# A change to a kernel

A Trainium2 kernel in raw Bass. Each change is traced through the code before it is run; then its result is given, and at the end why.

## The inputs

From the reference program:

~~~python
D_MODEL = 1024
BATCH = 1
SEQ = 512
DEPTH = 1
GRID_W = 64
CTX_LEN = 256
D_FF = 2816
MACARON_WEIGHT = 0.5
S5_WIDTH = 512
S5_GROUP = 16
S5_GROUPS = S5_WIDTH // S5_GROUP
S5_STATE = 64
GLA_HEADS = 4
GLA_DK = 64
GLA_DV = 128
GLA_KEY = GLA_HEADS * GLA_DK
GLA_VAL = GLA_HEADS * GLA_DV
GLA_GATE_RANK = 16
GLA_GATE_NORM = 16.0
GLA_CHUNK = 64
N_DIR = 2
N_BRANCH = 2
N_MOD = 9
RMS_EPS = 1e-6
D_IN = S5_WIDTH + 2 * GLA_KEY + 2 * GLA_VAL + N_DIR * GLA_GATE_RANK + N_BRANCH * D_MODEL
kernel_name = 'hybrid_s5_gla_macaron_dit_layer'
f32 = jnp.float32
~~~

The reference program's inputs, by name, type and shape:

~~~text
x: float32 [1, 512, 1024]
c: float32 [1, 1024]
ctx: float32 [1, 256, 1024]
c_ctx: float32 [1024]
ada_w: float32 [1, 1024, 9216]
ada_b: float32 [1, 9216]
ffn1_norm: float32 [1, 1024]
ffn1_w_gate: float32 [1, 1024, 2816]
ffn1_w_up: float32 [1, 1024, 2816]
ffn1_w_down: float32 [1, 2816, 1024]
mix_norm: float32 [1, 1024]
w_in: float32 [1, 1024, 4128]
s5_lambda_re: float32 [1, 2, 32, 64]
s5_lambda_im: float32 [1, 2, 32, 64]
s5_log_dt: float32 [1, 2, 32]
s5_b_re: float32 [1, 2, 32, 64, 16]
s5_b_im: float32 [1, 2, 32, 64, 16]
s5_c_re: float32 [1, 2, 32, 16, 64]
s5_c_im: float32 [1, 2, 32, 16, 64]
s5_d: float32 [1, 512]
s5_glu_w: float32 [1, 512, 512]
s5_glu_b: float32 [1, 512]
s5_out: float32 [1, 512, 1024]
gla_gate_up: float32 [1, 2, 16, 256]
gla_gate_b: float32 [1, 2, 256]
gla_norm: float32 [1, 512]
gla_out: float32 [1, 512, 1024]
w_o: float32 [1, 1024, 1024]
ffn2_norm: float32 [1, 1024]
ffn2_w_gate: float32 [1, 1024, 2816]
ffn2_w_up: float32 [1, 1024, 2816]
ffn2_w_down: float32 [1, 2816, 1024]
final_norm: float32 [1024]
~~~

## The kernel

This version passes the check below. Parts that the changes do not touch are left out, as marked.

~~~python
from contextlib import ExitStack
import math
import numpy as np
import concourse.bass as bass
from concourse import mybir
F32 = mybir.dt.float32
F32R = mybir.dt.float32r
I32 = mybir.dt.int32
ALU = mybir.AluOpType
ACT = mybir.ActivationFunctionType
AX = mybir.AxisListType
P = 128
D = 1024
KD = D // P
FF = 2816
NL, NC = 512, 256
NT = NL + NC
# ... lines 18 to 22 left out
CH = 8
NCH = NT // CH
# ... lines 25 to 34 left out
SEG = 4
NSEG = FF // P // SEG
TAIL = FF // P - NSEG * SEG
SLOTS = 4
USEG = 2 * SEG + 4
FFN_UNITS = NSEG * USEG + 2 * TAIL + 4
class Seg:
    def __init__(self, jobs, tiles, side, late=False):
        self.jobs, self.step = jobs, 2 if side else 1
# ... lines 44 to 49 left out
    def down(self, k):
        return self.jobs + self.down0 + k
# ... lines 52 to 55 left out
        self.reps, self.tiles, self.side, self.segs, self.units, self.jobs = reps, tiles, side, segs, units, jobs
# ... lines 57 to 59 left out
def _parts(spec):
    parts, segs, units, jobs = [], 0, 0, 0
    for reps, tiles, side, late in spec:
        p = Part(reps, tiles, side, late, segs, units, jobs)
        parts.append(p)
        segs, units, jobs = segs + reps, units + reps * p.useg, jobs + reps * p.jseg
    return parts, jobs
# ... lines 67 to 73 stand in the diff
ADA_MIX = 7
# ... lines 75 to 77 left out
def ada_added(g, k):
    return sum(KD * ada_vecs(q) for q in range(ADA_START, g)) + k * ada_vecs(g)
# ... lines 80 to 83 left out
UNIT, JOB = {}, {}
# ... lines 85 to 100 left out
_number(JOB, [("vec", 1), ("x", KD), ("row1", 1), ("lam", 1), ("spread", 1), ("col1", 1), ("row0", 1), ("col0", 1), ("skip", 1),
              ("ffn1", FFN1_JOBS), ("norm1", 0), ("q0", 1), ("q1", 1), ("glr", 1), ("k", 2), ("z0", 1), ("z1", 1),
              ("v", 4), ("u0", 1), ("vt", 6), ("gla", GLA_JOBS), ("chunks", 32), ("gb", 8), ("ga", 8), ("merge", len(MERGE_ORDER)),
# ... lines 104 to 109 stand in the diff
    n = JOB["gla"]
# ... lines 111 to 113 left out
    assert n == JOB["chunks"]
# ... lines 115 to 120 left out
    for _ in range(_count):
# ... lines 122 to 124 left out
    for name, count, jobs in (("k", 2, JOB["k"]), ("q0", 1, JOB["q0"]), ("glr", 1, JOB["glr"]), ("q1", 1, JOB["q1"]), ("v", 4, JOB["v"]),
                              ("gb", 8, JOB["gb"]), ("ga", 8, JOB["ga"]), ("wo", 4, JOB["wo"])):
# ... lines 127 to 149 left out
def build(nc, a, out):
# ... lines 151 to 157 left out
    def place(name, shape, dt, at=None):
        size = int(np.prod(shape[1:])) * 4
        off = top[0] if at is None else at
        t = nc.alloc_sbuf_tensor_at(name, shape, dt, offset=off)
        if at is None:
            top[0] += (size + 63) // 64 * 64
        assert off + size <= nc.sbuf_usable_end, (name, off + size)
        return t
    KB = 1024
    w_raw = place("w_raw", [P, SLOTS, 1024], F32)
    w_hi_at = top[0]
    w_hi = place("w_hi", [P, SLOTS, 1024], F32R)
    w_lo_at = top[0]
    w_lo = place("w_lo", [P, SLOTS, 1024], F32R)
    h_at = top[0]
    h_hi = place("h_hi", [P, KD, NT], F32R)
    h_lo = place("h_lo", [P, KD, NT], F32R)
# ... lines 175 to 179 left out
    mod = place("mod", [P, NADA, 2], F32)
# ... lines 181 to 194 left out
    act_hi = place("act_hi", [P, SEG, NT], F32R)
    act_lo = place("act_lo", [P, SEG, NT], F32R)
    silu = place("silu", [P, 2, NT], F32)
# ... lines 198 to 200 left out
    s5_at = top[0] - 2 * NT * 4
    ada_at = (nc.sbuf_usable_end - 4 * (ADA_RING + 2) * D) // 64 * 64
# ... lines 203 to 302 left out
    s5t = place("s5t", [P, 16, DG], F32, at=s5t_at)
# ... lines 304 to 314 stand in the diff
        return ps[:, 5 + 2 * c, 0:int(np.prod(shape))].rearrange("p (k g) -> p k g", g=DG)
    def turned(c):
        return (lat, ctx_)[c % 2](MJ["yt", c // 2])
    def both(j, n):
        return ps[:, 2 * (j % 4):2 * (j % 4) + 2, 0:n]
    def ada_cols(j, c0=0):
# ... lines 321 to 326 left out
    HALF = [slice(0, NL // 2), slice(NL // 2, NL)]
# ... lines 328 to 345 left out
    with ExitStack() as es:
        def sem(name):
            return es.enter_context(nc.semaphore(name))
        job_done = sem("job_done")
        slot_read = [sem(f"slot_read{s}") for s in range(4)]
# ... lines 351 to 357 stand in the diff
        acc_ok = sem("acc_ok")
# ... lines 359 to 385 left out
        hb_ok = sem("hb_ok")
# ... lines 387 to 398 left out
        h_ok = sem("h_ok")
# ... lines 400 to 406 stand in the diff
        c_out = [sem("c_out0"), sem("c_out1")]
# ... lines 408 to 410 left out
        x_spilled = sem("x_spilled")
# ... lines 412 to 418 stand in the diff
        yl_ok = sem("yl_ok")
        glu_sig = sem("glu_sig")
# ... lines 421 to 429 stand in the diff
# ... lines 430 to 443 left out
# ... lines 444 to 449 stand in the diff
                eng.wait_ge(slot_read[j % 4], j // 4)
        def was_read(eng, j):
# ... lines 452 to 457 stand in the diff
# ... lines 458 to 462 left out
        def _(sp):
            def unit(n, src, view):
                s = n % 4 if isinstance(n, int) else None
                sp.wait_ge(w_split, n + 1)
                sp.dma_start(view, src).then_inc(w_here[s], 16)
            def raw(s, k, c):
                return w_raw[:, s, 0:k * c].rearrange("p (k c) -> p k c", k=k)
# ... lines 470 to 496 left out
            def ffn(first, pre, parts, with_ada):
                wg, wu, wd = (a[f"{pre}_{w}"][0] for w in ("w_gate", "w_up", "w_down"))
                gu_src = [w.rearrange("(k p) c -> p k c", p=P) for w in (wg, wu)]
                wd_src = wd.rearrange("(k p) c -> p k c", p=P)
                def seg(part, i):
                    tiles = part.tiles
                    u0 = first + part.units
                    n = i * part.useg + u0
                    f0 = part.segs * SEG
                    if part.side:
                        s5_batch(i)
                    for v in range(2 * tiles):
                        if with_ada and part.segs + i == 0 and v < 2:
                            continue
                        s = (u0 + v) % 4
                        sp.wait_ge(w_split, n + (v + 1))
                        sp.dma_start(raw(s, KD, P), gu_src[v % 2][:, :, bass.ds(i * (SEG * P) + (f0 + v // 2) * P, P)])\
                            .then_inc(w_here[s], 16)
                        if with_ada and part.segs + i == 0:
                            for k in ((), (), (), (0, 1), (), (), (), (2, 3, 4))[v]:
                                ada_tile(ADA_START, k, k < ADA_RING)
                        if not with_ada and part.segs + i == 0:
                            for k in ((0,), (1,), (), (), (), (), (), (2, 3, 4))[v]:
                                ada_tile(ADA_MIX + 1, k)
                    for v in range(4):
                        if part.segs + i == 0:
                            for k in ((), (5, 6), (7,), ())[v]:
                                ada_tile(ADA_START if with_ada else ADA_MIX + 1, k)
                        s = (u0 + 2 * tiles + v) % 4
                        sp.wait_ge(w_split, n + (2 * tiles + v + 1))
                        sp.dma_start(raw(s, tiles, 256), wd_src[:, bass.ds(i * SEG + f0, tiles), 256 * v:256 * v + 256])\
                            .then_inc(w_here[s], 16)
                for part in parts:
                    for i in range(part.reps):
                        seg(part, i)
# ... lines 532 to 602 left out
            for q in range(8):
                n = UNIT["wo"] + q
                unit(n, w_o[:, :, P * q:P * q + P], raw(n % 4, KD, P))
                for k in ((0,), (1,), (), (), (2,), (3,), (4,), (5, 6, 7))[q]:
                    ada_tile(ADA_MIX, k, k < ADA_RING)
                if q == 3:
                    for c in range(4):
# ... lines 610 to 615 stand in the diff
                    sp.dma_start(out[0, P * t:P * t + P, c], out_sb[:, t, c]).then_inc(out_done, 16)
            sp.wait_ge(out_done, 16 * 8)
        @block.gpsimd
        def _(pool):
            pool.sem_inc(w_split, 4)
# ... lines 621 to 627 left out
            def parts(s, cols, made):
# ... lines 629 to 631 left out
                pool.tensor_tensor(w_lo[:, s, 0:cols], w_raw[:, s, 0:cols], w_hi[:, s, 0:cols].bitcast(F32),
                                   ALU.subtract).then_inc(w_split, 1)
            def split(n, cols):
                pool.wait_ge(w_here[n % 4], 16 * (n // 4 + 1))
                is_done(pool, last_user(n - 4))
                parts(n % 4, cols, n + 1)
            def ffn(units, jobs, parts_, fresh):
                def seg(part, i):
                    js = Seg(jobs + part.jobs, part.tiles, part.side)
                    for v in range(part.useg):
                        n = units + part.units + v
                        pool.wait_ge(w_here[n % 4], i * (4 * part.useg) + 16 * (n // 4 + 1))
                        if fresh and n < 4:
                            is_done(pool, JOB["row1"])
                        else:
                            user = js.gu(v - 4) if v >= 4 else js.jobs - KD + 2 * v + 1
# ... lines 648 to 654 stand in the diff
                        seg(part, i)
            ffn(UNIT["ffn1"], JOB["ffn1"], PARTS1, True)
            n = UNIT["q0"]
            while n < UNIT["ffn2"]:
# ... lines 659 to 661 left out
                if n == UNIT["k"] + 1:
# ... lines 663 to 670 left out
                    pool.affine_select(out=tri[:, 1, :], in_=tri[:, 1, :], compare_op=ALU.is_ge, fill=0.0, base=0,
# ... lines 672 to 677 stand in the diff
                last = None
                first = True
                for n, term in enumerate(terms):
                    if len(term) == 2:
                        pe.wait_ge(*term)
                        continue
                    sh, sl, moving = term
# ... lines 685 to 811 left out
                def part(v, k, c):
                    wh, wl = wv((units + v) % 4, KD, P)
                    for r, (st, h) in enumerate(((wl, h_hi), (wh, h_lo), (wh, h_hi))):
                        last = pe.matmul(lat(jobs + v)[:, c], st[:, k, :], h[:, k, c], start=(k == 0 and r == 0),
                                         stop=(k == KD - 1 and r == 2))
                    if k == KD - 1 and c is HALF[1]:
                        last.then_inc(job_done, 1)
# ... lines 819 to 835 left out
            def ffn(units, jobs, parts, n, norms, act_base):
                two = n == NT
                def seg(part, i):
# ... lines 839 to 859 left out
                    for v in range(joint, 2 * tiles):
# ... lines 861 to 865 left out
                        pe.wait_ge(w_split, un + (v + 5))
# ... lines 867 to 869 left out
                        wh, wl = wv(s, KD, P)
                        terms = []
                        for k in range(KD):
                            if v == 0 and part.segs == 0:
                                terms.append((h_ok, KD * norms + k + 1))
                            if two:
                                mv = [(h_hi[:, k, 384 * q:384 * q + 384], h_lo[:, k, 384 * q:384 * q + 384],
                                       (lat, ctx_)[q](j)[:, 0:384]) for q in range(2)]
                            else:
                                mv = [(h_hi[:, k, 0:NL], h_lo[:, k, 0:NL], lat(j))]
                            terms.append((wh[:, k, :], wl[:, k, :], mv))
                        last = split_mm(terms)
                        if two and g and v == (1 if nth else 2 * tiles - 1):
# ... lines 883 to 888 stand in the diff
                        if part.side:
                            slot_free(js.side(v))
                            s5_side(i, v, js.side(v))
                    def down_step(e, k):
                        v, q = e // 2, e % 2
                        j = js.down(e)
                        if k == 0:
                            if q == 0:
                                pe.wait_ge(w_split, un + (2 * tiles + v + 5))
                            slot_free(j)
                        wh, wl = wv((u0 + 2 * tiles + v) % 4, tiles, 256)
# ... lines 900 to 1194 left out
            def out_job(q, j, c):
                n = UNIT["wo"] + q
                pe.wait_ge(w_split, n + 5)
# ... lines 1198 to 1204 left out
                split_mm(terms).then_inc(job_done, 1)
# ... lines 1206 to 1208 left out
            for q in range(4):
# ... lines 1210 to 1212 left out
                elif q == 1:
# ... lines 1214 to 1219 stand in the diff
                    transpose(ctx_(JOB["out"] + t)[:, P * k:P * k + P], xg[:, k, P * t:P * t + P])
            row_sums(JOB["norm3"], NL)
            for t in range(4):
# ... lines 1223 to 1228 left out
                last.then_inc(job_done, 1)
        @block.scalar
        def _(act):
            own = [0]
            def link(ins):
                own[0] += 1
                ins.then_inc(act_own, 1)
                act.wait_ge(act_own, own[0])
# ... lines 1237 to 1300 left out
            def norm(q, j, n):
                if q == 3:
                    act.activation(oms[:, 0:1], eps[:, :], ACT.Sqrt)
                for k in range(KD):
                    was_read(act, (JOB["wo"], JOB["norm3"] - KD)[q - 2] + k)
                    act.wait_ge(ssq_ok, KD * (q - 1) + k - 1)
                    act.activation(silu[:, k % 2, 0:n], x[:, k, 0:n], ACT.Square).then_inc(sq_ok, 1)
# ... lines 1308 to 1316 left out
                for k in range(KD):
                    act.wait_ge(xn_ok, KD * q + k + 1)
                    act.activation(h_hi[:, k, 0:n], gu[:, k % 2, 0:n], ACT.Identity, bias=mod[:, 24 * q + k, 0:1])\
                        .then_inc(h_hi_ok, 1)
            def ada_tile(g, k):
# ... lines 1322 to 1328 stand in the diff
                    for f in range(part.tiles):
                        jg, ju = js.gu(2 * f), js.gu(2 * f + 1)
                        dst, src = silu[:, f % 2, 0:n], lat(jg)
                        if n == NT:
                            dst, src = dst.rearrange("p (b c) -> p b c", b=2), both(jg, 384)
                        act.wait_ge(job_done, (jg + 1) + i * part.jseg)
                        act.activation(dst, src, ACT.Silu).then_inc(slot_read[jg % 4], 1)
# ... lines 1336 to 1338 left out
                        if part.side:
                            j = js.side(2 * f)
                            act.wait_ge(job_done, (j + 1) + i * part.jseg)
                            s5_side(i, f, j)
                            s5_out(i, f, (slot_read[j % 4], (j // 4 + 1) + i * (part.jseg // 4)))
                        dst, src = act_hi[:, f, 0:n], lat(ju)
                        if n == NT:
# ... lines 1346 to 1351 stand in the diff
                            act.wait_ge(k_ok, i * 2 + (f // 2 + 1))
# ... lines 1353 to 1356 left out
                for part in parts:
# ... lines 1358 to 1361 left out
            for k in range(KD):
                for c, v in ((slice(0, NL), 0), (slice(NL, NT), 1)):
                    ins = act.activation(h_hi[:, k, c], scaled[:, k, c], ACT.Identity, bias=mod[:, k, v:v + 1])
                ins.then_inc(h_hi_ok, 1)
# ... lines 1366 to 1538 left out
            def gated(c):
                act.wait_ge(ya_ok, c + 1)
                act.activation(ya_hi[:, c, :], lat(MJ["glu", c]), ACT.Copy).then_inc(yah_ok, 1)
# ... lines 1542 to 1578 left out
            for k in range(KD):
# ... lines 1580 to 1582 left out
                elif k == 4:
                    wo_square_b(3)
# ... lines 1585 to 1591 stand in the diff
                j = JOB["out"] + t
                is_done(act, j)
                act.activation(out_sb[:, t, 0:512], ctx_(j), ACT.Copy, scale=root[:, t:t + 1]).then_inc(out_low, 1)
        @block.vector
        def _(dve):
            own = [0]
            def link(ins):
                own[0] += 1
                ins.then_inc(dve_own, 1)
                dve.wait_ge(dve_own, own[0])
            TT, TS, STT = dve.tensor_tensor, dve.tensor_scalar, dve.scalar_tensor_tensor
# ... lines 1603 to 1606 left out
            dve.sem_inc(s5_in_used, 1)
            dve.sem_inc(b_out, 16)
            dve.sem_inc(k_out, 16)
# ... lines 1610 to 1738 left out
            def add_square(q, k, n):
                q = q - 1
                dve.wait_ge(sq_ok, KD * q + k + 1)
                if k == 0:
                    dve.tensor_copy(ssq[:, 0:n], silu[:, 0, 0:n]).then_inc(ssq_ok, 1)
                else:
                    dve.wait_ge(ssq_ok, KD * q + k)
                    TT(ssq[:, 0:n], ssq[:, 0:n], silu[:, k % 2, 0:n], ALU.add).then_inc(ssq_ok, 1)
# ... lines 1747 to 1753 left out
            def norm(q, n):
# ... lines 1755 to 1757 left out
                def xn(k):
                    if k >= 2:
                        dve.wait_ge(h_ok, KD * q + k - 1)
                    for c, v in parts:
                        ins = STT(gu[:, k % 2, c], x[:, k, c], amul[:, q, k, v:v + 1], rstd(j, c), ALU.mult, ALU.mult)
                    ins.then_inc(xn_ok, 1)
                    if k == KD - 1:
                        dve.wait_ge(xn_ok, KD * q + KD)
                        dve.sem_inc(slot_read[(j + 1) % 4], 1)
                dve.wait_ge(cols_ok, q + 1)
                xn(0)
                for k in range(KD):
# ... lines 1770 to 1773 left out
                    for c, v in parts:
# ... lines 1775 to 1780 stand in the diff
                    js = Seg(jobs + part.jobs, tiles, part.side, part.late)
                    a0 = act_base + part.segs * SEG
                    s5_n[0] = 0
                    def done(j):
                        dve.wait_ge(job_done, (j + 1) + i * part.jseg)
                    def read(j):
                        dve.wait_ge(slot_read[j % 4], (j // 4 + 1) + i * (part.jseg // 4))
                    nth = part.segs + i
                    ada = ((0, 3), (3, 6), (6, 8), (8, 8))
                    ada_here_now = q == 0 and 0 < nth < ADA_MIX - ADA_START
                    for f_ in range(tiles):
# ... lines 1792 to 1795 left out
                        if part.side:
                            if f_ == 0:
                                read(js.side(0))
                                dve.sem_inc(s5_in_used, 1)
# ... lines 1800 to 1803 left out
                        if n == NT:
                            hi, lo, sl = (t.rearrange("p (b c) -> p b c", b=2) for t in (hi, lo, sl))
                            up = both(ju, 384)
# ... lines 1807 to 1810 left out
                        STT(up, up, 0.5, sl, ALU.mult, ALU.mult).then_inc(gu_ok, 1)
                        dve.wait_ge(gu_ok, i * SEG + (a0 + f_ + 1))
                        dve.wait_ge(act_hi_ok, i * SEG + (a0 + f_ + 1))
                        TT(lo, up, hi.bitcast(F32), ALU.subtract).then_inc(act_lo_ok, 1)
                        dve.wait_ge(act_lo_ok, i * SEG + (a0 + f_ + 1))
                        dve.sem_inc(slot_read[ju % 4], 1)
# ... lines 1817 to 1822 stand in the diff
                                    ada_add(ADA_START, k)
                            if f_ == 2:
                                s5_powers()
                        if part.side:
                            j = js.side(2 * f_ + 1)
                            if f_ + 1 < SEG:
# ... lines 1829 to 1834 left out
                    for k in range(KD):
# ... lines 1836 to 1840 left out
                        ins = STT(x[:, k, 0:NL], lat(j), mod[:, g, 0:1], x[:, k, 0:NL], ALU.mult, ALU.add)
                        if n == NT:
                            ins = STT(x[:, k, NL:NT], ctx_(j)[:, 0:NC], mod[:, g, 1:2], x[:, k, NL:NT],
                                      ALU.mult, ALU.add)
# ... lines 1845 to 1850 stand in the diff
                        late_down(js)
                        return
                    if tiles == TAIL:
                        add_square(q + 1, KD - 1, n)
                    read(js.down(KD - 1))
                    assert not part.side or s5_n[0] == S5_LINKS
# ... lines 1857 to 2088 left out
                def part(c, r):
                    v = scan_part(c, shape)[r]
                    if len(shape) == 3:
                        v = v.rearrange("p (a b) g -> p a b g", a=shape[0])
                    return v
# ... lines 2094 to 2126 left out
            def yb_low(c):
                dve.wait_ge(ybh_ok, c + 1)
# ... lines 2129 to 2135 stand in the diff
                yb_low(c)
            for t in range(5):
                take_mb(t)
            for c in range(4):
                dve.wait_ge(yh_ok, c + 1)
                TT(y_lo[:, c, :].rearrange("p (k t) -> p t k", t=CH), turned(c).rearrange("p (t k) -> p t k", t=CH),
                   y_hi[:, c, :].bitcast(F32).rearrange("p (k t) -> p t k", t=CH), ALU.subtract).then_inc(yl_ok, 1)
                if c % 2:
                    dve.wait_ge(yl_ok, c + 1)
                    dve.sem_inc(slot_read[MJ["yt", c // 2] % 4], 1)
            for t in (5, 6):
                take_mb(t)
            def ya_low(c):
                j = MJ["glu", c]
                dve.wait_ge(yah_ok, c + 1)
                TT(ya_lo[:, c, :], lat(j), ya_hi[:, c, :].bitcast(F32), ALU.subtract).then_inc(slot_read[j % 4], 1)
# ... lines 2152 to 2160 left out
            def m_low(t):
                dve.wait_ge(mh_ok, t + 1)
                j = JOB["ma"] + t
                TT(m_lo[:, t, :], lat(j), m_hi[:, t, :].bitcast(F32), ALU.subtract).then_inc(m_ok, 1)
                dve.wait_ge(m_ok, t + 1)
# ... lines 2166 to 2172 stand in the diff
                    m_low(t - 1)
                dve.wait_ge(gate_a_used, t + 1)
                TT(lat(j), lat(j), mb[:, t, :], ALU.add).then_inc(m32_ok, 1)
# ... lines 2176 to 2252 left out
            for k in range(KD):
                if k + 1 < KD:
# ... lines 2255 to 2260 stand in the diff
            for t in range(4):
# ... lines 2262 to 2283 left out
~~~

## The check

Each version is built for the chip and then run in the instruction-level simulator with its race detector on. The run must end, and the outputs must be finite and agree with the reference within bounds. A version can fail by a data race, a semaphore race, a deadlock, NaN or inf, wrong values, a read of memory that it has not written, or a refusal by the build. The simulator fills memory that was never written with NaN and refuses most reads of bytes that still belong to an earlier tile.

## Change 1, to the kernel above

~~~diff
--- before.py
+++ after.py
@@ -67,7 +67,19 @@
 BATCHES = G // 8
 assert BATCHES == NSEG - 1
 PARTS1, FFN1_JOBS = _parts([(1, SEG, False, False), (NSEG - 1, SEG, True, False), (1, TAIL, False, True)])
-PARTS2, FFN2_JOBS = _parts([(NSEG, SEG, False, False), (1, TAIL, False, False)])
+PARTS2, SEG0_JOBS = _parts([(1, SEG, False, False)])
+PAIRS = (FF // P - SEG) // 2
+FFN2_JOBS = SEG0_JOBS + KD * PAIRS
+HT = NL // 2
+HK = KD // 2
+PRODUCTS = ("p1", "p7", "p6", "p4", "p5", "p2", "p3")
+NPROD = len(PRODUCTS)
+RAW_BLOCK = {"p1": (0, 0), "p4": (1, 1), "p2": (0, 1)}
+SUMS = ("p7", "p5", "p6", "p3")
+BY_DVE = ("p6", "p5")
+LEAD = 7
+T_ORDER = (0, 2, 1, 3)
+T_BANKS = (1, 0, 1, 1)
 ADA_START = 2
 ADA_RING0, ADA_RING = 6, 2
 ADA_EARLY = 4
@@ -104,6 +116,30 @@
               ("ma", KD), ("wo", KD), ("ada7", 1), ("wo_b", 4), ("ffn2", FFN2_JOBS),
               ("norm3", 1), ("out", 4)])
 NADA = 9 * KD
+STAGES = [("group", 0), ("group", 1)]
+for _m in range(1, PAIRS - 1):
+    STAGES += [("group", 2 * _m), ("down", _m - 1), ("group", 2 * _m + 1)]
+STAGES += [("group", 2 * PAIRS - 2), ("group", 2 * PAIRS - 1), ("down", PAIRS - 2), ("down", PAIRS - 1)]
+GROUPS = 2 * PAIRS
+STAGE = {key: n for n, key in enumerate(STAGES)}
+BLOCKS, BLOCK0 = [], []
+for _kind, _n in STAGES:
+    BLOCK0.append(len(BLOCKS))
+    BLOCKS += [(_kind, _n, i) for i in range(NPROD if _kind == "group" else 4)]
+PAIR_UNIT0 = UNIT["ffn2"] + USEG
+def by_dve(kind, n, i):
+    return kind == "group" and PRODUCTS[i] in BY_DVE
+POOL_LOWS = [sum(not by_dve(*b) for b in BLOCKS[:n + 1]) for n in range(len(BLOCKS))]
+def block_of(kind, n, i):
+    return BLOCK0[STAGE[kind, n]] + i
+def stage_unit(kind, n):
+    return PAIR_UNIT0 + 2 * STAGE[kind, n]
+def down_job(m, e):
+    return JOB["ffn2"] + SEG0_JOBS + KD * m + e
+def half_slot(b):
+    return (2 * (PAIR_UNIT0 % 4) + b) % (2 * SLOTS)
+DOWN_BANKS = [(4, 5, 6, 4, 5, 6, 0, 1)] * (PAIRS - 2) + [(0, 1, 2, 0, 1, 2, 0, 1), (4, 5, 6, 2, 4, 5, 6, 2)]
+assert JOB["norm3"] == down_job(PAIRS, 0)
 GJ = {("z", 0): JOB["z0"], ("z", 1): JOB["z1"], ("u", 0): JOB["u0"]}
 MJ = {key: JOB["merge"] + n for n, key in enumerate(MERGE_ORDER)}
 def _gla_jobs():
@@ -304,11 +340,46 @@
     lam_in = place("lam_in", [DG, 2, P], F32, at=s5t_at + 4 * KB)
     out_sb = place("out_sb", [P, 4, D], F32, at=h_at)
     xg = place("xg", [P, KD, NL], F32, at=h_at + 16 * KB)
+    st_at = s5_at + 2 * NT * 4
+    tx_hi = place("tx_hi", [P, 2, HK, HT], F32R, at=st_at)
+    tx_lo = place("tx_lo", [P, 2, HK, HT], F32R, at=st_at + 8 * KB)
+    part_sb = place("part_sb", [P, 2, 3, HT], F32, at=st_at + 16 * KB)
+    assert st_at + 22 * KB <= ada_at
+    wsum = place("wsum", [P, 2, 2, HK * P], F32, at=ada_at)
+    def t_hi(i):
+        return h_hi[:, HK * i:HK * i + HK, NL:NT] if i < 2 else tx_hi[:, i - 2, :, :]
+    def t_lo(i):
+        return h_lo[:, HK * i:HK * i + HK, NL:NT] if i < 2 else tx_lo[:, i - 2, :, :]
+    def half_of(w, b):
+        r = half_slot(b)
+        return w[:, r // 2, HK * P * (r % 2):HK * P * (r % 2) + HK * P]
+    def down_half(w, b):
+        return half_of(w, b).rearrange("p (k c) -> p k c", c=256)
+    def raw_block(q, f, k):
+        return w_raw[:, (stage_unit("group", q) + f) % 4, HK * P * k:HK * P * k + HK * P]
+    def raw_down(m, i):
+        both_k = w_raw[:, (stage_unit("down", m) + i // 2) % 4, :].rearrange("p (k c) -> p k c", k=2)
+        return both_k[:, :, 256 * (i % 2):256 * (i % 2) + 256]
     ps = nc.alloc_psum_tensor("ps", [P, 8, 512], F32)
     def lat(j):
         return ps[:, 2 * (j % 4), :]
     def ctx_(j):
         return ps[:, 2 * (j % 4) + 1, :]
+    def bank_of(q, name):
+        return ps[:, 4 * (q % 2) + "abc".index(name), 0:HT]
+    def last_quarter(q):
+        return ps[:, 4 * (q % 2) + 1, HT:2 * HT]
+    def sum_of(q, name):
+        return {"p7": wsum[:, q % 2, 0, :], "p3": wsum[:, q % 2, 1, :], "p6": ps[:, 3, :], "p5": ps[:, 7, :]}[name]
+    def quarters_of(q):
+        return ((1, 0, bank_of(q, "b")), (1, 1, last_quarter(q)), (0, 0, bank_of(q, "c")), (0, 1, bank_of(q, "a")))
+    def block_source(q, i):
+        name = PRODUCTS[i]
+        return raw_block(q, *RAW_BLOCK[name]) if name in RAW_BLOCK else sum_of(q, name)
+    def odd_bank(n, b):
+        return ps[:, 4 * n + 1 + 2 * b, :].rearrange("p (k c) -> p k c", c=HT)
+    def two(t, b):
+        return t[:, 2 * b:2 * b + 2, :]
     def lam_p(c):
         return ps[:, 2 * c + 1, :].rearrange("p (k g) -> p k g", g=DG)
     def scan_part(c, shape):
@@ -351,7 +422,9 @@
         w_here = [sem(f"w_here{s}") for s in range(4)]
         w_split = sem("w_split")
         hi_made = sem("hi_made")
-        ada_here0 = [[sem(f"ada_first{g}_{k}") for k in range(KD)] for g in range(2)]
+        ada_here0 = [[sem(f"ada_first{g}_or_gate{g}_{k}") for k in range(KD)] for g in range(2)]
+        gate_a_in, gate_b_in = ada_here0
+        GATE_IN = 2 * 16
         ada_here = [sem(f"ada_here{s}") for s in range(ADA_RING)]
         row_ok = sem("row_ok")
         row_half_ok = sem("row_half_ok")
@@ -400,7 +473,6 @@
         dve_own = sem("dve_own")
         act_own = sem("act_own")
         pool_own = sem("pool_own")
-        slot_taken = sem("slot_taken")
         s5_act = sem("s5_act")
         s5_dve = sem("s5_dve")
         bp_ok = sem("bp_ok")
@@ -412,7 +484,6 @@
         x_back = sem("x_back")
         st_here = [sem(f"st_here{s}") for s in range(3)]
         scan_step = sem("scan_step")
-        scan_done = sem("scan_done")
         states_ok = sem("states_ok")
         turned_ok = sem("turned_ok")
         yh_ok = sem("yh_ok")
@@ -421,9 +492,7 @@
         ya_ok = sem("ya_ok")
         yah_ok = sem("yah_ok")
         gate_out = [sem("gate_out0"), sem("gate_out1")]
-        gate_a_in = [sem(f"gate_a_in{s}") for s in range(KD)]
         gate_a_used = sem("gate_a_used")
-        gate_b_in = [sem(f"gate_b_in{s}") for s in range(KD)]
         gla_c = sem("gla_c")
         masks_ok = sem("masks_ok")
         z_a = sem("z_a")
@@ -444,6 +513,22 @@
         out_low = sem("out_low")
         out_high = sem("out_high")
         out_done = sem("out_done")
+        h_copied = sem("h_copied")
+        t_made = sem("t_made")
+        t_hi_ok = sem("t_hi_ok")
+        t_ok = sem("t_ok")
+        a21_copied = sem("a21_copied")
+        sum_ok = sem("sum_ok")
+        sum_lo = sem("sum_lo")
+        block_hi = sem("block_hi")
+        block_lo = sem("block_lo")
+        product_ok = sem("product_ok")
+        part_ok = sem("part_ok")
+        quarter_ok = sem("quarter_ok")
+        silu_ok = sem("silu_ok")
+        gated_ok = sem("gated_ok")
+        gated_hi = sem("gated_hi")
+        gated_lo = sem("gated_lo")
         block = es.enter_context(nc.Block())
         def wait_read(eng, j):
             if j >= 4:
@@ -452,6 +537,23 @@
             eng.wait_ge(slot_read[j % 4], j // 4 + 1)
         def is_done(eng, j):
             eng.wait_ge(job_done, j + 1)
+        def product_done(eng, q, i):
+            eng.wait_ge(product_ok, NPROD * q + i + 1)
+        def block_consumed(eng, b):
+            kind, n, i = BLOCKS[b]
+            if kind == "group":
+                product_done(eng, n, i)
+            else:
+                is_done(eng, down_job(n, 2 * i + 1))
+        def block_free(eng, b):
+            if b < 2 * SLOTS:
+                is_done(eng, down_job(0, 0) - KD + 2 * (b // 2) + 1)
+            else:
+                block_consumed(eng, b - 2 * SLOTS)
+        def raw_here(eng, n):
+            eng.wait_ge(w_here[n % 4], 16 * (n // 4 + 1))
+        def pool_low_made(eng, b):
+            eng.wait_ge(block_lo, POOL_LOWS[b])
         S5_LINKS = 4 + 12 + 2
         SMALL = 7
         def ada_src(g, k):
@@ -610,6 +712,25 @@
                         was_read(sp, MJ["glu", c])
                     sp.dma_start(x[:, :, 0:NL], x_scr).then_inc(x_back, 16)
             ffn(UNIT["ffn2"], "ffn2", PARTS2, False)
+            gu2 = [a[f"ffn2_{w}"][0].rearrange("(k p) c -> p k c", p=P) for w in ("w_gate", "w_up")]
+            wd2 = a["ffn2_w_down"][0].rearrange("(k p) c -> p k c", p=P)
+            def raw_read(st, v):
+                if st < 2:
+                    sp.wait_ge(w_split, PAIR_UNIT0 + 2 * st + v + 1)
+                elif STAGES[st - 2][0] == "group":
+                    pool_low_made(sp, BLOCK0[st - 2] + NPROD - 1)
+                else:
+                    pool_low_made(sp, BLOCK0[st - 2] + 2 * v + 1)
+            for st, (kind, nth) in enumerate(STAGES):
+                for v in range(2):
+                    n = PAIR_UNIT0 + 2 * st + v
+                    raw_read(st, v)
+                    if kind == "group":
+                        c0 = (SEG + 2 * (nth // 2) + v) * P
+                        sp.dma_start(raw(n % 4, KD, P), gu2[nth % 2][:, :, c0:c0 + P]).then_inc(w_here[n % 4], 16)
+                    else:
+                        k0 = SEG + 2 * nth
+                        sp.dma_start(raw(n % 4, 2, 512), wd2[:, k0:k0 + 2, 512 * v:512 * v + 512]).then_inc(w_here[n % 4], 16)
             for t in range(4):
                 for ready, c in ((out_low, slice(0, 512)), (out_high, slice(512, D))):
                     sp.wait_ge(ready, t + 1)
@@ -648,7 +769,6 @@
                             if not fresh and part.segs + i == 0 and v < 4:
                                 user = JOB["wo_b"] + v
                             pool.wait_ge(job_done, i * part.jseg + (user + 1))
-                        pool.sem_inc(slot_taken, 1)
                         parts(n % 4, part.tiles * 256 if v >= 2 * part.tiles else 1024, i * part.useg + (n + 1))
                 for part in parts_:
                     for i in range(part.reps):
@@ -672,6 +792,15 @@
                                        pattern=[[-1, P]], channel_multiplier=1).then_inc(masks_ok, 1)
                 n += 1
             ffn(UNIT["ffn2"], JOB["ffn2"], PARTS2, False)
+            for b, (kind, n, i) in enumerate(BLOCKS):
+                if by_dve(kind, n, i):
+                    continue
+                pool.wait_ge(block_hi, b + 1)
+                if kind == "down":
+                    src, hi, lo = raw_down(n, i), down_half(w_hi, b), down_half(w_lo, b)
+                else:
+                    src, hi, lo = block_source(n, i), half_of(w_hi, b), half_of(w_lo, b)
+                pool.tensor_tensor(lo, src, hi.bitcast(F32), ALU.subtract).then_inc(block_lo, 1)
         @block.tensor
         def _(pe):
             def split_mm(terms):
@@ -883,6 +1012,7 @@
                             pe.wait_ge(acc_ok, ada_added(g, KD))
                             last = ada_sums(ada_cols(j, ADA_COL), g)
                         if not two and nth == 0 and v == 2 * tiles - 1:
+                            pe.wait_ge(t_ok, 4)
                             pe.wait_ge(acc_ok, ada_added(ADA_MIX + 1, KD))
                             last = ada_sums(ada_late(j), ADA_MIX + 1)
                         last.then_inc(job_done, 1)
@@ -1214,6 +1344,78 @@
                     half_spread(0)
             norm_count[0] = 2
             ffn(UNIT["ffn2"], JOB["ffn2"], PARTS2, NL, 2, FF // P)
+            def plain(k, h):
+                return [w[:, HK * k:HK * k + HK, HT * h:HT * h + HT] for w in (h_hi, h_lo)]
+            moving = {"p1": plain(0, 0), "p2": plain(1, 0), "p3": plain(1, 1)}
+            for name, t in (("p5", 0), ("p6", 1), ("p7", 2), ("p4", 3)):
+                moving[name] = [t_hi(t), t_lo(t)]
+            def block_product(q, i, bank, opens, closes):
+                b, name = block_of("group", q, i), PRODUCTS[i]
+                if name in BY_DVE:
+                    pe.wait_ge(sum_lo, len(BY_DVE) * q + BY_DVE.index(name) + 1)
+                else:
+                    pool_low_made(pe, b)
+                wh, wl = (half_of(w, b).rearrange("p (k c) -> p k c", c=P) for w in (w_hi, w_lo))
+                mh, ml = moving[name]
+                for k in range(HK):
+                    for r, (st, mv) in enumerate(((wl, mh), (wh, ml), (wh, mh))):
+                        last = pe.matmul(bank_of(q, bank), st[:, k, :], mv[:, k, :], start=(opens and k == 0 and r == 0),
+                                         stop=(closes and k == HK - 1 and r == 2), skip_group_check=True)
+                last.then_inc(product_ok, 1)
+            def bank_read(q, name):
+                if q < 2:
+                    for j in range(down_job(0, 0) - 4, down_job(0, 0)):
+                        if 2 * (j % 4) == 4 * q + "abc".index(name):
+                            was_read(pe, j)
+                    return
+                m = q // 2 - 1 - (q % 2 == 0 or q == GROUPS - 1)
+                for e, bank in enumerate(DOWN_BANKS[m] if m >= 0 else ()):
+                    if bank == 4 * (q % 2) + "abc".index(name) and bank not in DOWN_BANKS[m][e + 1:]:
+                        was_read(pe, down_job(m, e))
+            def group(q):
+                if q >= 2:
+                    pe.wait_ge((silu_ok, gated_lo)[q % 2], 4 * (q // 2))
+                bank_read(q, "a")
+                block_product(q, 0, "a", True, False)
+                if q == 0:
+                    pe.wait_ge(t_ok, 8)
+                bank_read(q, "b")
+                block_product(q, 1, "b", True, False)
+                pe.wait_ge(part_ok, 3 * q + 1)
+                block_product(q, 2, "a", False, False)
+                pe.wait_ge(part_ok, 3 * q + 2)
+                block_product(q, 3, "b", False, True)
+                pe.wait_ge(part_ok, 3 * q + 3)
+                block_product(q, 4, "a", False, False)
+                bank_read(q, "c")
+                block_product(q, 5, "c", True, True)
+                pe.wait_ge(quarter_ok, 3 * q + 2)
+                block_product(q, 6, "a", False, True)
+            def down(m):
+                banks, f = DOWN_BANKS[m], 2 * (m % 2)
+                pe.wait_ge(gated_lo, 4 * m + 4)
+                for e in range(KD):
+                    i = e // 2
+                    b = block_of("down", m, i)
+                    if e % 2 == 0:
+                        pool_low_made(pe, b)
+                    if banks[e] in banks[:e]:
+                        was_read(pe, down_job(m, max(n for n in range(e) if banks[n] == banks[e])))
+                    elif banks[e] < 3:
+                        pe.wait_ge(silu_ok, min(4 * m + 8, 4 * PAIRS))
+                        if m == PAIRS - 1:
+                            was_read(pe, down_job(m - 1, 5))
+                    elif m == PAIRS - 1 or banks[e] >= 4:
+                        pe.wait_ge(gated_lo, 4 * m + 4)
+                    wh, wl = down_half(w_hi, b), down_half(w_lo, b)
+                    c = slice(P * (e % 2), P * (e % 2) + P)
+                    for k in range(2):
+                        for r, (st, mv) in enumerate(((wl, act_hi), (wh, act_lo), (wh, act_hi))):
+                            last = pe.matmul(ps[:, banks[e], :], st[:, k, c], mv[:, f + k, 0:NL], start=(k == 0 and r == 0),
+                                             stop=(k == 1 and r == 2))
+                    last.then_inc(job_done, 1)
+            for kind, n in STAGES:
+                (group if kind == "group" else down)(n)
             for k in range(4):
                 pe.wait_ge(xg_ok, k + 1)
                 for t in range(4):
@@ -1322,7 +1524,7 @@
                 s = k % ADA_RING
                 act.wait_ge(acc_ok, ada_slot_free(g, k))
                 act.dma_start(ada_w[:, s, :], ada_src(g, k)).then_inc(ada_here[s], 16)
-            def ffn(jobs, parts, n, act_base):
+            def ffn(jobs, parts, n, act_base, blocks_of_h=None):
                 def seg(part, i):
                     js = Seg(jobs + part.jobs, part.tiles, part.side)
                     g = ADA_START + part.segs + i
@@ -1346,6 +1548,8 @@
                             dst, src = dst.rearrange("p (b c) -> p b c", b=2), both(ju, 384)
                         act.wait_ge(gu_ok, i * SEG + (act_base + part.segs * SEG + f + 1))
                         act.activation(dst, src, ACT.Copy).then_inc(act_hi_ok, 1)
+                        if blocks_of_h:
+                            blocks_of_h(f)
                         if n == NT and part.segs == 0 and f == 0:
                             s5_trig()
                         if part.side and f % 2:
@@ -1585,7 +1789,87 @@
             root_half(1)
             for k in range(KD):
                 hi_half(1, k)
-            ffn(JOB["ffn2"], PARTS2, NL, FF // P)
+            def copy_h(n):
+                act.wait_ge(hb_ok, KD)
+                for b in range(2):
+                    act.activation(odd_bank(1 - n, b), two(h_hi[:, HK * n:HK * n + HK, HT:2 * HT], b).bitcast(F32), ACT.Copy)                        .then_inc(h_copied, 1)
+            def tile_hi(t):
+                for b in range(2):
+                    act.wait_ge(t_made, 2 * t + b + 1)
+                    act.activation(two(t_hi(T_ORDER[t]), b), odd_bank(T_BANKS[t], b), ACT.Copy).then_inc(t_hi_ok, 1)
+            def blocks_of_h(f):
+                if f == 0:
+                    copy_h(0)
+                    copy_h(1)
+                for t in ((), (0, 1), (2,), (3,))[f]:
+                    tile_hi(t)
+            ffn(JOB["ffn2"], PARTS2, NL, FF // P, blocks_of_h)
+            def copy_a21(q):
+                if q >= GROUPS:
+                    return
+                raw_here(act, stage_unit("group", q) + 1)
+                if q:
+                    act.wait_ge(sum_lo, 2 * q - 1)
+                    act.wait_ge(sum_ok, 4 * q)
+                act.activation(ps[:, 3, :], raw_block(q, 1, 0), ACT.Copy).then_inc(a21_copied, 1)
+            def prepare(b):
+                if b >= len(BLOCKS):
+                    return
+                kind, n, i = BLOCKS[b]
+                block_free(act, b)
+                if kind == "down":
+                    raw_here(act, stage_unit("down", n) + i // 2)
+                    act.activation(down_half(w_hi, b), raw_down(n, i), ACT.Copy).then_inc(block_hi, 1)
+                    return
+                if PRODUCTS[i] in RAW_BLOCK:
+                    raw_here(act, stage_unit("group", n) + RAW_BLOCK[PRODUCTS[i]][0])
+                else:
+                    act.wait_ge(sum_ok, 4 * n + SUMS.index(PRODUCTS[i]) + 1)
+                act.activation(half_of(w_hi, b), block_source(n, i), ACT.Copy).then_inc(block_hi, 1)
+                if i == 5:
+                    copy_a21(n + 1)
+            def group(q):
+                m = q // 2
+                def part(i, bank):
+                    product_done(act, q, i)
+                    if i == 0 and q >= 2:
+                        act.wait_ge(quarter_ok, 3 * q - 3)
+                    act.activation(part_sb[:, q % 2, i, :], bank_of(q, bank), ACT.Copy).then_inc(part_ok, 1)
+                def quarter(n):
+                    t, h, src = quarters_of(q)[n]
+                    c = slice(HT * h, HT * h + HT)
+                    if q % 2 == 0:
+                        if n < 3:
+                            act.wait_ge(quarter_ok, 3 * q + n + 1)
+                        else:
+                            product_done(act, q, 6)
+                        if n == 0 and m:
+                            act.wait_ge(gated_ok, 4 * m)
+                        act.activation(silu[:, t, c], src, ACT.Silu).then_inc(silu_ok, 1)
+                    else:
+                        act.wait_ge(gated_ok, 4 * m + n + 1)
+                        act.activation(act_hi[:, 2 * (m % 2) + t, c], src, ACT.Copy).then_inc(gated_hi, 1)
+                b = block_of("group", q, 0) + LEAD
+                for i in range(3):
+                    part(i, "aba"[i])
+                    prepare(b + i)
+                prepare(b + 3)
+                prepare(b + 4)
+                quarter(0)
+                prepare(b + 5)
+                quarter(1)
+                prepare(b + 6)
+                quarter(2)
+                quarter(3)
+            copy_a21(0)
+            for b in range(LEAD):
+                prepare(b)
+            for kind, n in STAGES:
+                if kind == "group":
+                    group(n)
+                else:
+                    for i in range(4):
+                        prepare(block_of("down", n, i) + LEAD)
             norm(3, JOB["norm3"], NL)
             act.wait_ge(rows_ok, 1)
             for t in range(4):
@@ -1775,6 +2059,122 @@
                         ins = STT(h_lo[:, k, c], gu[:, k % 2, c], mod[:, 24 * q + k, v:v + 1],
                                   h_hi[:, k, c].bitcast(F32), ALU.add, ALU.subtract)
                     ins.then_inc(h_ok, 1)
+            def tiles_of_h(f_):
+                def h_part(part, k, h, b):
+                    return two((h_hi, h_lo)[part][:, HK * k:HK * k + HK, HT * h:HT * h + HT], b).bitcast(F32)
+                def low(t):
+                    for b in range(2):
+                        dve.wait_ge(t_hi_ok, 2 * t + b + 1)
+                        TT(two(t_lo(T_ORDER[t]), b), odd_bank(T_BANKS[t], b), two(t_hi(T_ORDER[t]), b).bitcast(F32), ALU.subtract)                            .then_inc(t_ok, 1)
+                def chain(bank, *terms):
+                    for n, (flip, op, part, k, h) in enumerate(terms):
+                        for b in range(2):
+                            o, term = odd_bank(bank, b), h_part(part, k, h, b)
+                            ins = TT(o, *((term, o) if flip else (o, term)), op)
+                            if n == len(terms) - 1:
+                                ins.then_inc(t_made, 1)
+                            elif b:
+                                link(ins)
+                sub, add = ALU.subtract, ALU.add
+                if f_ == 0:
+                    dve.wait_ge(h_copied, 2)
+                    chain(1, (False, sub, 0, 0, 0), (False, add, 1, 0, 1), (False, sub, 1, 0, 0))
+                elif f_ == 1:
+                    dve.wait_ge(h_copied, 4)
+                    chain(0, (False, sub, 0, 0, 1), (False, add, 1, 1, 1), (False, sub, 1, 0, 1))
+                    low(0)
+                    low(1)
+                elif f_ == 2:
+                    chain(1, (True, sub, 0, 1, 1), (False, add, 1, 1, 1))
+                    low(2)
+                else:
+                    chain(1, (True, sub, 0, 1, 0), (False, add, 1, 1, 0))
+                    low(3)
+            def weight_sums(q):
+                if q >= GROUPS:
+                    return
+                if q >= 2:
+                    pool_low_made(dve, block_of("group", q - 2, NPROD - 1))
+                for f in range(2):
+                    raw_here(dve, stage_unit("group", q) + f)
+                dve.wait_ge(a21_copied, q + 1)
+                dve.wait_ge(*((sum_lo, 2 * q) if q else (t_ok, 8)))
+                (a11, a12), a22 = (raw_block(q, 0, k) for k in range(2)), raw_block(q, 1, 1)
+                s3, s1, s2, s4 = (sum_of(q, name) for name in SUMS)
+                a21 = s2
+                TT(s3, a11, a21, ALU.subtract).then_inc(sum_ok, 1)
+                TT(s1, a21, a22, ALU.add).then_inc(sum_ok, 1)
+                dve.wait_ge(sum_ok, 4 * q + 2)
+                TT(s2, s1, a11, ALU.subtract).then_inc(sum_ok, 1)
+                dve.wait_ge(sum_ok, 4 * q + 3)
+                TT(s4, a12, s2, ALU.subtract).then_inc(sum_ok, 1)
+            def sums_ahead(b):
+                if b < len(BLOCKS) and BLOCKS[b][0] == "group" and BLOCKS[b][2] == NPROD - 1:
+                    weight_sums(BLOCKS[b][1] + 1)
+            def low_ahead(b):
+                if b < len(BLOCKS) and by_dve(*BLOCKS[b]):
+                    _, q, i = BLOCKS[b]
+                    dve.wait_ge(block_hi, b + 1)
+                    TT(half_of(w_lo, b), sum_of(q, PRODUCTS[i]), half_of(w_hi, b).bitcast(F32), ALU.subtract).then_inc(sum_lo, 1)
+            def st_group(q):
+                m, up = q // 2, q % 2
+                bank_a, bank_b, bank_c = (bank_of(q, n) for n in "abc")
+                s1, s7, s2 = (part_sb[:, q % 2, n, :] for n in range(3))
+                def gated(n):
+                    t, h, val = quarters_of(q)[n]
+                    if n < 3:
+                        dve.wait_ge(quarter_ok, 3 * q + n + 1)
+                    else:
+                        product_done(dve, q, 6)
+                    dve.wait_ge(silu_ok, 4 * m + n + 1)
+                    STT(val, val, 0.5, silu[:, t, HT * h:HT * h + HT], ALU.mult, ALU.mult).then_inc(gated_ok, 1)
+                def low(n):
+                    t, h, val = quarters_of(q)[n]
+                    f, c = 2 * (m % 2) + t, slice(HT * h, HT * h + HT)
+                    dve.wait_ge(gated_hi, 4 * m + n + 1)
+                    TT(act_lo[:, f, c], val, act_hi[:, f, c].bitcast(F32), ALU.subtract).then_inc(gated_lo, 1)
+                def event(i):
+                    b = block_of("group", q, i)
+                    sums_ahead(b + LEAD)
+                    low_ahead(b + LEAD - 1)
+                for i in range(3):
+                    event(i)
+                product_done(dve, q, 3)
+                dve.wait_ge(part_ok, 3 * q + 3)
+                TT(bank_b, bank_b, s2, ALU.add).then_inc(quarter_ok, 1)
+                event(3)
+                product_done(dve, q, 4)
+                TT(last_quarter(q), bank_a, s7, ALU.add).then_inc(quarter_ok, 1)
+                event(4)
+                if up:
+                    gated(0)
+                    gated(1)
+                product_done(dve, q, 5)
+                TT(bank_c, bank_c, s1, ALU.add).then_inc(quarter_ok, 1)
+                event(5)
+                if up:
+                    gated(2)
+                    low(0)
+                    low(1)
+                    gated(3)
+                    low(2)
+                    low(3)
+                event(6)
+            def st_down(m):
+                for e in range(KD):
+                    j = down_job(m, e)
+                    is_done(dve, j)
+                    STT(x[:, e, 0:NL], ps[:, DOWN_BANKS[m][e], :], mod[:, 64 + e, 0:1], x[:, e, 0:NL], ALU.mult, ALU.add)\
+                        .then_inc(slot_read[j % 4], 1)
+                    if m == PAIRS - 1 and e:
+                        add_square(3, e - 1, NL)
+                    if e % 2:
+                        b = block_of("down", m, e // 2)
+                        sums_ahead(b + LEAD)
+                        low_ahead(b + LEAD - 1)
+                if m == PAIRS - 1:
+                    add_square(3, KD - 1, NL)
+                was_read(dve, down_job(m, KD - 1))
             def ffn(jobs, parts, n, q, act_base):
                 def seg(part, i):
                     tiles = part.tiles
@@ -1817,6 +2217,7 @@
                         if nth == 0 and q:
                             for k in range(*ada[f_]):
                                 ada_add(ADA_MIX + 1, k)
+                            tiles_of_h(f_)
                         if q == 0 and part.segs == 0:
                             if f_ == 1:
                                 for k in range(5, KD):
@@ -1845,6 +2246,10 @@
                         ins.then_inc(slot_read[j % 4], 1)
                         if ada_here_now and k == 3:
                             ada_add(ADA_START + nth, KD - 1)
+                        if q and k == 3:
+                            weight_sums(0)
+                        if q and k == 6:
+                            low_ahead(block_of("group", 0, 2))
                         if tiles == TAIL and k:
                             add_square(q + 1, k - 1, n)
                     if part.late:
@@ -2129,7 +2534,7 @@
                 TT(yb_lo[:, c, :], r_sb[:, c, :], yb_hi[:, c, :].bitcast(F32), ALU.subtract).then_inc(yb_ok, 1)
             def take_mb(t):
                 j = MJ["mb", t]
-                dve.wait_ge(gate_b_in[t], 16)
+                dve.wait_ge(gate_b_in[t], GATE_IN)
                 is_done(dve, j)
                 TT(mb[:, t, :], lat(j), gate_b[:, t, :], ALU.mult).then_inc(slot_read[j % 4], 1)
             for c in range(4):
@@ -2166,7 +2571,7 @@
                 dve.sem_inc(slot_read[j % 4], 1)
             for t in range(KD):
                 j = JOB["ma"] + t
-                dve.wait_ge(gate_a_in[t], 16)
+                dve.wait_ge(gate_a_in[t], GATE_IN)
                 is_done(dve, j)
                 TT(lat(j), lat(j), gate_a[:, t, :], ALU.mult).then_inc(gate_a_used, 1)
                 if t:
@@ -2255,6 +2660,10 @@
                     xn_half(1, k + 1)
                 low_half(1, k)
             ffn(JOB["ffn2"], PARTS2, NL, 2, FF // P)
+            low_ahead(block_of("group", 0, 4))
+            weight_sums(1)
+            for kind, n in STAGES:
+                (st_group if kind == "group" else st_down)(n)
             was_read(dve, JOB["norm3"])
             dve.reciprocal(root[:, 0:4], root[:, 0:4]).then_inc(rows_ok, 1)
             dve.wait_ge(rows_ok, 1)
~~~

### Trace

1. The diff, hunk by hunk.
- Constants: ffn2 keeps one ordinary segment. The other 18 row tiles become `PAIRS` = 9 pairs of seven-product blocks.
- Schedule tables: `STAGES`, `BLOCKS`, `POOL_LOWS`, `DOWN_BANKS`, job and unit helpers.
- Placement: `tx_hi`, `tx_lo` and `part_sb` at `st_at`, `wsum` at `ada_at`, views of `h_hi`/`h_lo` columns 512 to 767, PSUM views of banks 0 to 7.
- Semaphores: gate semaphores share `ada_here0` with `GATE_IN` = 32; `slot_taken` and `scan_done` go; sixteen are added.
- Helpers: `block_free`, `raw_here`, `pool_low_made`.
- SP: loads two units a stage, gated by `raw_read`.
- Pool: `slot_taken` increment removed; low parts of blocks follow `block_hi`.
- PE: wait on `t_ok` 4 before the late ada sums, then `group` and `down`.
- ACT: `copy_h`, `tile_hi`, `copy_a21`, `prepare`, `group`.
- DVE: `tiles_of_h`, `weight_sums`, `low_ahead`, `st_group`, `st_down`, two gate waits at 32.

2. Algebra. `RAW_BLOCK` gives p1=A11, p4=A22, p2=A12. `weight_sums` gives A11-A21, A21+A22, that minus A11, and A12 minus the last. The chains give B12-B11, B22-B12, B22-T1 and, with `flip`, B21-T2, which is the negative of T4; so p4 is rightly added. Bank a holds P1, P1+P6, then +P5, then +P3; bank b holds P7+P4 plus part 2; bank c holds P2 plus part 0. All four quarters come out right.

3. Operands. Does a DVE instruction take two PSUM inputs? `TT(s2, s1, a11)` has bank 7 and SBUF; `TT(s4, a12, s2)` has SBUF and bank 3; `TT(last_quarter(q), bank_a, s7)` has bank a and `part_sb`. One PSUM input each. Pool's lows skip p6 and p5, the two whose source is PSUM, through `by_dve`. Legal.

4. T tiles. `chain(1, ...)` at f_=0 waits for `h_copied` 2 and f_=1 for 4, matching the copies. Could f_=2 overwrite bank 5 or 7 under ACT's read? `low(0)` waited for `t_hi_ok` 2 first. PE's `t_ok` 4 needs only DVE's f_=1, so no cycle forms there. The bank of `ada_late(j)` is in a left-out line.

5. Stage numbering. Group 0, group 1, group 2, down 0, group 3, group 4, down 1, group 5 are stages 0 to 7. Blocks: group 0 is 0-6, group 1 is 7-13, group 2 is 14-20, down 0 is 21-24, group 3 is 25-31. Stage s uses units PAIR_UNIT0+2s and +1, so with four raw slots stage 4 reuses stage 2's slots.

6. Hi and lo reuse. Block b uses the same half slot as block b mod 8. For b<8, `block_free` waits for seg 0's down jobs 2*(b//2)+1, whose slot is the same. For b=27 it waits for block 19, product 5 of group 2. The reuse is ordered.

7. PE banks. For q=3, `bank_read` gives m=0 and waits for jobs e=3, 4, 5 on banks 4, 5, 6. For q=4, m=0 and banks 0, 1 wait for e=6, 7, bank 2 being covered by `silu_ok` 8. For q=17, m=6; group 15 waited there already and `gated_lo` 32 covers it. down(8) on bank 2 waits for down_job(7,5). Data order on these banks holds.

8. PSUM sharing between ACT and DVE. On an even group `quarter(0)` reads bank b columns 0-255 after `quarter_ok` 3q+1, while `TT(last_quarter(q), ...)` writes columns 256-511 of the same bank. Does anything order the two? DVE waits only for product 4, ACT only for the earlier count. The Trainium skill's PSUM page says that two engines in one bank and quadrant collide even at disjoint columns. The overlap depends on timing, so this is a possible fault.

9. Raw loads against ACT order, first trips. `prepare(b)` ends with `if i == 5: copy_a21(n + 1)`, and `copy_a21` begins `raw_here(act, stage_unit("group", q) + 1)`.
- `prepare(5)`: `copy_a21(1)` needs stage 1, loaded after `w_split`. Met.
- `prepare(12)`: `copy_a21(2)` needs stage 2, which SP loads after `pool_low_made(sp, BLOCK0[0] + 6)`, block 6. ACT prepared block 6 before the stage loop. Met.

10. The middle trip. In ACT's group(1), b = 7+7 = 14, and `prepare(b + 5)` is `prepare(19)`: group 2, i=5. Its activation raises `block_hi` to 20. Then `copy_a21(3)` waits for unit PAIR_UNIT0+9, in stage 4.
- SP loads it in `raw_read(4, 1)`. `STAGES[2]` is a group, so SP waits in `pool_low_made(sp, BLOCK0[2] + NPROD - 1)`, which is block 20.
- Pool makes the low of block 20 only after `pool.wait_ge(block_hi, b + 1)`, value 21.
- The 21st `block_hi` comes from `prepare(20)`, which is `prepare(b + 6)`, after `quarter(1)`. It stands behind the wait inside `prepare(19)` in ACT's own stream.

So ACT waits for SP, SP for Pool, and Pool for ACT.

11. Can the count be met otherwise? `w_here[s]` gains 16 per unit of that slot. Unit n-4 (stage 2) brings it to 16*(n//4); the wait asks for 16*(n//4+1). No other printed increment touches it in this phase. `POOL_LOWS[20]` counts block 20, p3, not a DVE block, so `block_lo` cannot reach it without that block. The cycle depends on no timing.

12. Remaining places, briefly. `part_sb` reuse waits for `quarter_ok` 3q-3, the last read of group q-2. Reuse of `silu` waits for `gated_ok` 4m. The gate wait of 32 fits one first ada load plus one gate load; the gate loads themselves are left out. Occupants of `st_at` before this phase are left out too.

13. Weighing. Step 10's cycle is certain on every schedule and arrives while ACT is in group 1. Step 8's collision could come earlier, in group 0, but only if the accesses overlap or the detector asks for bank order. The forecast is that the run stops with ACT, SP and Pool waiting for each other; the data race ranks second.

Verdict before the run: it deadlocks (chance of passing: 3 in 100).

### Result

The version failed with a data race.

~~~text
PsumBankConflict: PSUM bank conflict (core 0): Activation READ(ps) and the earlier DVE READ(ps) both use PSUM bank 3, partitions 0-31, and nothing orders them: the earlier instruction is DVE instruction #971 and engine Activation is only synchronized with DVE instructions through #970.
Prior Instruction I-14615 : DVE TensorTensor wait:S[sum_ok]>=3 out=[dt.float32@wsum_161_set+512:[[2048, 128], [1, 512]]] in=[dt.float32@w_raw_49_set+3584:[[4096, 128], [1, 512]], dt.float32@ps_set+1536:[[4096, 128], [1, 512]]] op=AluOpType.subtract  update:S[sum_ok]++1
Current Instruction I-11697 : ACT Activation wait:S[sum_ok]>=3 out=[dt.float32r@w_hi_50_set:[[4096, 128], [1, 512]]] in=[dt.float32@ps_set+1536:[[4096, 128], [1, 512]], 0, 1, 0] func=ActivationFunctionType.Copy  update:S[block_hi]++1
~~~

## Trying a fix

ACT's copy to `w_hi` and DVE instruction #971 (I-14615) both read bank 3, each after `sum_ok` 3. DVE's is `TT(s4, a12, s2)`, which raises the count to 4. ACT's is `prepare(2)`, p6 of group 0, whose added wait `SUMS.index(PRODUCTS[i]) + 1` gives 3: `s2` is written, but its last reader may be running. ACT must wait for all four sums.

The same slip stands in quarters 0 and 1, which share bank b: ACT's `quarter(0)` meets DVE's `last_quarter` write or `gated(1)`, and DVE's `low(0)` meets `quarter(1)`. Each needs the second count.

Step 10's cycle is real too: `copy_a21(3)` precedes `prepare(20)`, yet SP awaits block 20's low. Raw weights are last read for p2, so its low is the right gate.

~~~diff
--- before.py
+++ after.py
@@ -719,5 +719,5 @@
                     sp.wait_ge(w_split, PAIR_UNIT0 + 2 * st + v + 1)
                 elif STAGES[st - 2][0] == "group":
-                    pool_low_made(sp, BLOCK0[st - 2] + NPROD - 1)
+                    pool_low_made(sp, BLOCK0[st - 2] + PRODUCTS.index("p2"))
                 else:
                     pool_low_made(sp, BLOCK0[st - 2] + 2 * v + 1)
@@ -1825,5 +1825,5 @@
                     raw_here(act, stage_unit("group", n) + RAW_BLOCK[PRODUCTS[i]][0])
                 else:
-                    act.wait_ge(sum_ok, 4 * n + SUMS.index(PRODUCTS[i]) + 1)
+                    act.wait_ge(sum_ok, 4 * n + len(SUMS))
                 act.activation(half_of(w_hi, b), block_source(n, i), ACT.Copy).then_inc(block_hi, 1)
                 if i == 5:
@@ -1841,5 +1841,5 @@
                     if q % 2 == 0:
                         if n < 3:
-                            act.wait_ge(quarter_ok, 3 * q + n + 1)
+                            act.wait_ge(quarter_ok, 3 * q + max(n, 1) + 1)
                         else:
                             product_done(act, q, 6)
@@ -1848,5 +1848,5 @@
                         act.activation(silu[:, t, c], src, ACT.Silu).then_inc(silu_ok, 1)
                     else:
-                        act.wait_ge(gated_ok, 4 * m + n + 1)
+                        act.wait_ge(gated_ok, 4 * m + max(n, 1) + 1)
                         act.activation(act_hi[:, 2 * (m % 2) + t, c], src, ACT.Copy).then_inc(gated_hi, 1)
                 b = block_of("group", q, 0) + LEAD
@@ -2132,5 +2132,5 @@
                     t, h, val = quarters_of(q)[n]
                     f, c = 2 * (m % 2) + t, slice(HT * h, HT * h + HT)
-                    dve.wait_ge(gated_hi, 4 * m + n + 1)
+                    dve.wait_ge(gated_hi, 4 * m + max(n, 1) + 1)
                     TT(act_lo[:, f, c], val, act_hi[:, f, c].bitcast(F32), ALU.subtract).then_inc(gated_lo, 1)
                 def event(i):
~~~

`sum_ok` 4 follows every DVE read of bank 3 in the sums. The bank b waits separate both engines, and DVE issues `gated(1)` before `low(0)`, so they add no cycle. Block 19's low needs only `block_hi` 20, raised before `copy_a21(3)`. Sum readers are ordered earlier by `sum_ok`. The risk is a further fault late in the phase or in left-out occupants of `st_at` and the odd banks. Chance of passing: 70 in 100.

The patched version failed with a data race.

~~~text
PsumBankConflict: PSUM bank conflict (core 0): DVE READ(ps) and the earlier PE WRITE(ps) both use PSUM bank 5, partitions 0-31, and nothing orders them: the earlier instruction is PE instruction #7930 and engine DVE is only synchronized with PE instructions through #7914. Two engines may not access one 2048-byte PSUM bank within the same 32-partition quadrant at the same time, reads included and whether or not their bytes overlap (here partitions 0-127 on PE and 0-127 on DVE): the bank is one single-ported RAM per partition and the hardware does not arbitrate. On trn2 the NEFF runs to completion and NRT reports TRAINIUM_NC_ERROR_TYPE_PSUM_COLLISION (NRT_EXEC_COMPLETED_WITH_ERR, code 1004), a colliding read can return corrupted data and a colliding Activation or DVE write is mostly dropped; measured for every pairing of a PE write, an Activation read or write and a DVE read or write in one block, clean across quadrants and across banks. Order the two with a semaphore wait, or put them on different banks. (neuron-cc's scheduler fences such pairs, in a pass concourse does not run; Tile 
~~~

### A second try, on top of the first

The run shows no bank 3 conflict and no deadlock: the first faults seem gone, and another that they hid shows. The message, cut at its end, has a DVE read of bank 5 synchronized through PE #7914, while PE #7930 wrote that bank. `DOWN_BANKS[8]` puts e=5 in bank 5. Jobs 6 and 7 hold six matmuls each, then come the four transposes of k=0: 6 + 6 + 4 is 16, the distance, so the writer is likely the t=3 transpose. `ctx_(JOB["out"] + t)` takes odd banks and waits only for `xg_ok`, likely raised once x row k is ready. The old jobs used even banks; the added `DOWN_BANKS` broke that. PE must await the last down job's read. One wait after the stage loop covers every bank before transposes and `row_sums`.

~~~diff
--- before.py
+++ after.py
@@ -1417,4 +1417,5 @@
             for kind, n in STAGES:
                 (group if kind == "group" else down)(n)
+            was_read(pe, down_job(PAIRS - 1, KD - 1))
             for k in range(4):
                 pe.wait_ge(xg_ok, k + 1)
~~~

DVE raises `slot_read` for job e=7 after its reads of all earlier down banks, bank 5 included, so each later PE write is ordered. DVE's reads need PE's finished jobs and ACT's squares, none of which await the transposes, so no cycle should form. The remaining doubt is that the reader was another DVE instruction, or that the left-out tail or the values hide a further fault. Chance of passing: 80 in 100.

The patched version passed the check.

The pass confirms that the patched version closes both reported conflicts; a chip did not run it. The patch cures them by ordering. It also adds more order than needed: p7, whose sum is in SBUF, needs only `sum_ok` 4n+1, and PE now awaits e=7 although bank 5 is last read at e=5. That the writer of bank 5 was the t=3 transpose, and when `xg_ok` rises, were inferred past left-out lines. The pass fits that reading but does not name the writer. The `max(n, 1)` waits and SP's gate were not tested alone.

## Why change 1 failed

The rule, from the messages and the Trainium skill's PSUM page: two engines that access one bank and quadrant at the same time collide, reads against reads included, and a colliding read can return wrong data. A count that proves a bank written does not make it free. Before the change ffn2's gate, up and down results were in even banks, apart from the transposes' odd ones. Both pairs could harm a chip whenever they overlap.

The trace in hindsight. Step 3 stopped short. Its counts of PSUM inputs are right, but it looked at `TT(s4, a12, s2)` for nothing else and closed with "Legal." No step set that read of bank 3 beside ACT's `block_source` read.

Step 7 checked banks among groups and down jobs and ended with "Data order on these banks holds." It did not go on to the transposes after the stage loop, which use odd banks through `ctx_`, as down job e=5 of the last pair now does.

Step 8 applied the right rule to a real exposure, but only for even groups; `gated(1)` and `low(0)` raise it in odd ones.

The cycle of steps 10 and 11 recounts correctly, though no run showed it, since the first run stopped earlier and the patched version has SP wait for p2's low instead. Step 13 ranked it first, although it needs ACT to reach group 1, and block 2 is prepared before that.

To carry over. When more than one engine uses results kept in PSUM, list every read and write of each bank and quadrant, and check that a wait orders those of different engines against each other, two reads included, and not only the reads after the write. When a change moves accumulators to other banks, follow those banks into the phase after it. Rank faults by where they stand in the instruction streams.
